# A change to a kernel

A Trainium2 kernel in raw Bass. Each change is traced through the code before it is run; then its result is given, and at the end why.

## The inputs

From the reference program:

~~~python
D_MODEL = 1024
BATCH = 1
SEQ = 1024
DEPTH = 1
DEC_BATCH = 8
DEC_SEQ = 4
PAST_LEN = 1024
PAGE_SIZE = 128
NSA_HEADS = 8
NSA_GROUPS = 2
NSA_HPG = NSA_HEADS // NSA_GROUPS
HEAD_DIM = 64
CMP_STRIDE = 16
CMP_LEN = 2 * CMP_STRIDE
CMP_HID = HEAD_DIM
SLC_BLOCK = 64
N_SEL = 16
WINDOW = 512
Q_BLOCK = 128
GLA_HEADS = 4
GLA_DK = 64
GLA_DV = 128
GLA_GATE_RANK = 16
GLA_TAU = 16.0
GLA_CHUNK = 64
D_FF = -(-8 * D_MODEL // (3 * 256)) * 256
EPS = 1e-6
NSA_Q = NSA_HEADS * HEAD_DIM
NSA_KV = 2 * NSA_GROUPS * HEAD_DIM
NSA_GATE = 3 * NSA_HEADS
GLA_QK = GLA_HEADS * GLA_DK
GLA_V = GLA_HEADS * GLA_DV
SPLIT_SIZES = (NSA_Q, NSA_KV, NSA_KV, NSA_KV, NSA_GATE, GLA_QK, GLA_QK, GLA_V, GLA_GATE_RANK, GLA_V, 2 * D_MODEL)
SPLIT_POINTS = tuple(int(s) for s in np.cumsum(SPLIT_SIZES)[:-1])
D_IN = sum(SPLIT_SIZES)
kernel_name = 'hybrid_nsa_gla_adaln_decoder_step'
~~~

The reference program's inputs, by name, type and shape:

~~~text
x_prompt: float32 [1, 1024, 1024]
x_sample: float32 [8, 4, 1024]
cache_cmp_kv: float32 [1, 80, 128, 2, 2, 64]
cache_slc_kv: float32 [1, 80, 128, 2, 2, 64]
state_win_kv: float32 [1, 8, 512, 2, 2, 64]
state_gla: float32 [1, 8, 4, 64, 128]
page_table: int32 [8, 8]
c_prompt: float32 [1, 1024]
c_sample: float32 [8, 1024]
w_ada: float32 [1, 1024, 6144]
b_ada: float32 [1, 6144]
g_pre_mix: float32 [1, 1024]
g_post_mix: float32 [1, 1024]
w_in: float32 [1, 1024, 4904]
cmp_w1_k: float32 [1, 2048, 64]
cmp_b1_k: float32 [1, 64]
cmp_w2_k: float32 [1, 64, 64]
cmp_pe_k: float32 [1, 32, 64]
cmp_w1_v: float32 [1, 2048, 64]
cmp_b1_v: float32 [1, 64]
cmp_w2_v: float32 [1, 64, 64]
cmp_pe_v: float32 [1, 32, 64]
w_gla_a2: float32 [1, 16, 256]
b_gla_a: float32 [1, 256]
gla_norm_g: float32 [1, 128]
w_nsa_o: float32 [1, 512, 1024]
w_gla_o: float32 [1, 512, 1024]
w_out: float32 [1, 1024, 1024]
g_pre_ffn: float32 [1, 1024]
g_post_ffn: float32 [1, 1024]
w_ff_gate: float32 [1, 1024, 2816]
w_ff_up: float32 [1, 1024, 2816]
w_ff_down: float32 [1, 2816, 1024]
~~~

## The kernel

This version passes the check below. Parts that the changes do not touch are left out, as marked.

~~~python
from contextlib import ExitStack
import numpy as np
import concourse.bacc as bacc
import concourse.bass as bass
from concourse import mybir
from concourse.bass_utils import run_bass_kernel_spmd
F32 = mybir.dt.float32
I32 = mybir.dt.int32
ALU = mybir.AluOpType
ACT = mybir.ActivationFunctionType
X = mybir.AxisListType.X
P = 128
D = 1024
KD = D // P
SEQ = 1024
QT = SEQ // P
NB = 8
DS = 4
ST = NB * DS
# ... lines 20 to 28 left out
HP = 4
GD = 2 * HD
GDK = 64
GDV = 128
# ... lines 33 to 37 left out
NCOND = 1 + NB
# ... lines 39 to 57 left out
Z_Q, Z_KC, Z_KS, Z_KW, Z_QG, Z_KG, Z_VC, Z_VS, Z_VW, Z_VG, ZU = 0, 4, 5, 6, 7, 9, 11, 12, 13, 14, 18
# ... lines 59 to 66 left out
def allocate(nc, ctx):
    m = Box()
    m.nc = nc
    def sb(name, shape, dt=F32):
        return ctx.enter_context(nc.sbuf_tensor(name, shape, dt))
    def sem(name):
        return nc.alloc_semaphore(name)
    m.sb, m.sem = sb, sem
    m.ps = ctx.enter_context(nc.psum_tensor("ps", [P, 8, 512], F32))
    m.ring = sb("ring", [P, SLOTS, KD, P])
# ... lines 77 to 85 left out
    m.work = m.big[:, at[4]:at[5]]
# ... lines 87 to 90 left out
    m.modT = sb("modT", [P, 48, NCOND])
    m.vecT = sb("vecT", [P, V_N])
    m.peT = sb("peT", [P, 64])
    m.ident = sb("ident", [P, P])
    m.acc = sb("acc", [P, T])
    m.agT = m.acc[0:32, :]
    m.gnT = sb("gnT", [24, ST])
    m.gates = sb("gates", [P, QT, 24])
    m.osT = sb("osT", [P, HP, ST])
# ... lines 100 to 106 stand in the diff
    z = m.zT[:, :, :].rearrange("p a b -> p (a b)")
    m.tail = z[:, Z_TAIL * T:ZU * T]
    m.vgf = m.vg[:, :, :, :].rearrange("p i h v -> p (i h v)")
    m.midw = z[:, Z_QG * T:Z_VC * T]
    m.w_in = [sem(f"weights_in_slot{i}") for i in range(SLOTS)]
    m.w_used = sem("weight_units_used")
    m.loads = [0] * SLOTS
# ... lines 114 to 117 left out
def dyn_block(w, unit):
    return w.rearrange("(k p) n -> p k n", p=P)[:, :, bass.ds(unit * P, P)]
def product(pe, out, w, rhs, first=True, last=True):
    nk = w.shape[1]
    for k in range(nk):
        ins = pe.matmul(out, w[:, k, :], rhs(k), start=first and k == 0, stop=last and k == nk - 1)
    return ins
def load_page(sp, m, I, cache, batch, j, half, out, done):
    page = sp.value_load(m.pt[0:1, bass.ds(batch * NPAGE + j, 1)], min_val=0, max_val=m.n_pool - 1)
    src = I[cache][0].rearrange("n t a g d -> n t (a g d)")[bass.ds(page, 1), :, half * GD:(half + 1) * GD]
# ... lines 128 to 139 stand in the diff
    for sec, g, plus in ((SC1, V_GPRE, 1.0), (GA1, V_GPOST, 0.0), (SC2, V_GPRE2, 1.0), (GA2, V_GPOST2, 0.0)):
        if a <= sec < b:
            v = m.modT[:, sec:sec + 8, :]
            dve.scalar_tensor_tensor(out=v, in0=v, scalar=plus, in1=col(g), op0=ALU.add, op1=ALU.mult).then_inc(step, 1)
            n += 1
    dve.wait_ge(step, n)
def first_layer_in_ring(m):
    return m.ring[:, 0:4].rearrange("p s k n -> p (s k n)").rearrange("p (t h) -> p t h", h=P)
def load_first_layer(sp, w, to, g, done):
    r = slice(64 * g, 64 * g + 64)
    sp.dma_start(to[r, :, r], w[0].rearrange("(t d) h -> d t h", d=HD)).then_inc(done, 16)
def gelu_act(act, sums, x, u, bias, r, cmp_mm, g_act, g_dve):
    act.wait_ge(cmp_mm, r + 1)
    act.activation(x, sums, ACT.Identity, bias=bias).then_inc(g_act, 1)
# ... lines 154 to 164 left out
def stage_prepare(m, I, O):
    nc, ps = m.nc, m.ps
# ... lines 167 to 179 left out
    mod_step = m.sem("modulation_steps")
# ... lines 181 to 190 left out
    NP = NB // 2
    assert 2 * 2 * NP == EARLY
    with nc.Block() as block:
        @block.sync
        def _(sp):
# ... lines 196 to 207 left out
            sp.dma_start(cr[1:NCOND, :], I["c_sample"]).then_inc(c_in, 16)
# ... lines 209 to 213 left out
            def round_(kv, it, first):
                for b in range(2):
                    if not first:
                        sp.wait_ge(page_free[b], it + NP * kv)
                    for j in range(NPAGE):
                        load_page(sp, m, I, "cache_cmp_kv", it * 2 + b, j, kv, pages[b][:, j, :], pages_in[b])
# ... lines 220 to 226 stand in the diff
            sp.wait_ge(w_set, 8)
            for g in range(2):
                load_first_layer(sp, I["cmp_w1_v"], w1[1], g, w_ok)
                sp.dma_start(m.w2[64 * g:64 * g + 64, 1, 64 * g:64 * g + 64], I["cmp_w2_v"][0]).then_inc(w_ok, 16)
            with sp.Fori(0, NP) as it:
                round_(1, it, False)
# ... lines 233 to 240 stand in the diff
            pool.wait_ge(id0, 1)
            pool.affine_select(out=m.ident[:, :], in_=m.ident[:, :], compare_op=ALU.not_equal, fill=1.0, base=0,
# ... lines 243 to 253 left out
        def _(pe):
# ... lines 255 to 259 left out
            for k in range(KD):
                ins = pe.transpose(ps[:, 6, 256 + 16 * k:256 + 16 * k + NCOND], cr[:, k * P:(k + 1) * P],
                                   m.ident[0:NCOND, 0:NCOND])
            ins.then_inc(rows_T, 1)
            pe.wait_ge(rows_out, 3)
            def turn(kv, it):
                for b in range(2):
                    pe.wait_ge(pages_in[b], it * 128 + 128 * (NP * kv + 1))
                    for j in range(NPAGE):
                        ins = pe.transpose(ps[:, 2 * b + j // 4, (j % 4) * P:(j % 4 + 1) * P], pages[b][:, j, :],
                                           m.ident[:, :])
                    ins.then_inc(page_free[b], 1)
# ... lines 272 to 278 stand in the diff
                    ins = pe.matmul(ps[:, 4, 0:2 * 63], w1[kv][:, t, :], kt[:, t % CS, :, t // CS:t // CS + 63],
                                    start=t == 0, stop=t == CL - 1)
                ins.then_inc(cmp_mm, 1)
            def outs(kv, it):
                pe.wait_ge(g_dve, it * 4 + 4 * (NP * kv + 1))
# ... lines 284 to 315 left out
        def _(act):
            act.dma_start(xs[:, 0:QT, :], I["x_prompt"][0].rearrange("(i p) d -> p i d", p=P)).then_inc(x_in, 16)
            act.dma_start(xs[0:ST, QT, :], I["x_sample"].rearrange("b s d -> (b s) d")).then_inc(x_in, 16)
            def round_(kv, it):
                for b in range(2):
                    act.wait_ge(page_free[b], it + (NP * kv + 1))
# ... lines 322 to 347 left out
            act.wait_ge(mod_step, 2)
            for g, (j, half) in enumerate(groups):
                if g % 2 == 0:
                    act.wait_ge(xT_done, g + 1)
                    act.activation(m.hT[:, j, half * 512:(half + 1) * 512], ps[:, g % 4, :], ACT.Identity,
                                   bias=m.modT[:, SH1 + j, 0:1], scale=m.modT[:, SC1 + j, 0:1]).then_inc(ev_act, 1)
        @block.vector
        def _(dve):
            dve.memset(ss, 1.0).then_inc(ms_done, 1)
# ... lines 357 to 363 stand in the diff
                dve.wait_ge(bias_mm, kv + 1)
                dve.tensor_tensor(m.cbias[:, kv:kv + 1], ps[:, 6, 400 + kv:401 + kv],
                                  m.vecT[:, V_B1K + kv:V_B1K + kv + 1], ALU.add).then_inc(bias_done, 1)
            def lay_out(kv, it):
                for b in range(2):
                    dve.wait_ge(page_free[b], it + (NP * kv + 1))
                    dve.tensor_copy(kt[:, :, b, 32:64].rearrange("p t n -> p n t"),
                                    ps[:, 2 * b + 1, :].rearrange("p (n t) -> p n t", t=CS)).then_inc(kt_done, 1)
            def write(kv, it):
                dve.wait_ge(out_mm, it + (NP * kv + 1))
# ... lines 374 to 381 left out
            for kv in range(2):
# ... lines 383 to 385 left out
                with dve.Fori(1, NP) as it:
# ... lines 387 to 389 left out
                write(kv, NP - 1)
                if kv == 0:
                    dve.wait_ge(sq_done, TT)
                    dve.tensor_scalar(ms, ss, 1.0 / D, EPS, ALU.mult, ALU.add).then_inc(ms_done, 1)
# ... lines 394 to 400 stand in the diff
                    dve.tensor_scalar(m.hT[:, j, half * 512:(half + 1) * 512], ps[:, g % 4, :],
                                      m.modT[:, SC1 + j, 0:1], m.modT[:, SH1 + j, 0:1], ALU.mult, ALU.add).then_inc(
# ... lines 403 to 406 left out
            dve.tensor_tensor(hs, pss, per_batch(m, SC1), ALU.mult).then_inc(mod_step, 1)
            dve.wait_ge(mod_step, 3)
            dve.tensor_tensor(hs, hs, per_batch(m, SH1), ALU.add)
    m.used += EARLY
    m.loads = [EARLY // 2] * 2 + [0] * 4
def per_batch(m, sec):
    return m.modT[:, sec:sec + 8, 1:NCOND].unsqueeze(3).to_broadcast([P, 8, NB, DS])
def load_query_unit(sp, m, I, u, slot):
    for g in range(2):
        sp.dma_start(m.ring[:, slot, :, g * HD:(g + 1) * HD],
                     w_block(I["w_in"][0], C_Q + (4 * g + u) * HD, n=HD)).then_inc(m.w_in[slot], 16)
def stage_project(m, I, O):
    nc, ps = m.nc, m.ps
    sgT = m.work[0:24, 0:T]
    kst = m.work[:, 1088:1088 + 2 * 512].rearrange("p (b c n) -> p b c n", b=2, c=4)
# ... lines 422 to 428 stand in the diff
    win_copied = m.sem("window_rows_copied")
    w_in = I["w_in"][0]
    narrow = m.work[:, 2400:2400 + KD * 56].rearrange("p (k n) -> p k n", n=56)
# ... lines 432 to 439 stand in the diff
            if i < QT:
# ... lines 441 to 450 left out
    stored = [16 * sum(len(stores(j)) for j in range(i % 2, i + 1, 2)) for i in range(TT)]
    with nc.Block() as block:
        @block.sync
        def _(sp):
# ... lines 455 to 470 stand in the diff
                for to, src in stores(i):
# ... lines 472 to 483 left out
        def _(pe):
            def unit(it, s):
                for n in range(NN):
                    pe.wait_ge(bank_free[3 * s + n], it + 1)
                    ins = product(pe, ps[:, 3 * s + n, 0:NW], m.ring[:, s],
                                  lambda k: m.hT[:, k, n * NW:(n + 1) * NW])
# ... lines 490 to 510 stand in the diff
                ins = product(pe, ps[0:56, n, 0:NW], narrow, lambda k: m.hT[:, k, n * NW:(n + 1) * NW])
                ins.then_inc(m.w_used if n == NN - 1 else summed, 1)
            for b in range(6):
                pe.wait_ge(bank_free[b], ZU // 2 + 1)
# ... lines 515 to 533 left out
        def ready(e, it, s, n):
            if n < NN - 1:
                e.wait_ge(summed, it * 4 + (2 * s + n + 1))
            else:
                e.wait_ge(m.w_used, it * 2 + (u0 + s + 1))
# ... lines 539 to 558 left out
        def _(dve):
            for b in (1, 3, 5):
                dve.sem_inc(bank_free[b], 1)
            with dve.Fori(0, ZU // 2) as it:
                for s, n in ((0, 1), (1, 0), (1, 2)):
# ... lines 564 to 571 stand in the diff
                dve.wait_ge(narrow_out, 3)
                dve.tensor_copy(m.agT[0:RANK, n * NW:(n + 1) * NW], ps[0:RANK, n, 0:NW]).then_inc(narrow_out, 1)
            dve.tensor_copy(m.gnT[:, :], sgT[:, SEQ:T])
            for i in range(TT):
# ... lines 576 to 581 left out
                    rows_dve, 1)
                dve.wait_ge(tposed, 3 * i + 3)
# ... lines 584 to 590 stand in the diff
    return ins
def stage_gla(m, I, O):
    nc, ps = m.nc, m.ps
    tail = m.zT[:, Z_TAIL:ZU, :].rearrange("p a b -> p (a b)")
    ogf = m.oglaT[:, :, :].rearrange("p a b -> p (a b)")
    W = m.work
# ... lines 597 to 599 left out
    S = tail[:, 0:17 * GDV].rearrange("p (c v) -> p c v", v=GDV)
# ... lines 601 to 629 left out
    sq, nrm, nrm_own, oT, ow = (m.sem("gla_squares"), m.sem("gla_rstd"), m.sem("gla_norm_steps"), m.sem("gla_transposed"),
# ... lines 631 to 634 left out
    with nc.Block() as block:
        @block.sync
        def _(sp):
# ... lines 638 to 643 left out
            for p in range(2):
# ... lines 645 to 647 left out
                sp.dma_start(O["gla_p"][0, 0].rearrange("(q h) k v -> q (h k) v", q=2)[p], S[:, 16, :]).then_inc(
# ... lines 649 to 697 left out
        def _(pe):
# ... lines 699 to 713 left out
            for p in range(2):
# ... lines 715 to 735 left out
                def sums(i):
                    for hh in range(2):
                        r = slice(64 * hh, 64 * hh + 64)
                        bank = 4 + 2 * (i % 2) + hh
# ... lines 740 to 782 left out
            for i in range(TT):
# ... lines 784 to 789 left out
                ins.then_inc(oT, 1)
        @block.scalar
        def _(act):
# ... lines 793 to 836 left out
            for i in range(TT):
                n = P if i < QT else ST
                act.wait_ge(oT, i + 1)
# ... lines 840 to 959 left out
    nc, ps = m.nc, m.ps
# ... lines 961 to 1011 left out
def stage_samples(m, I, O):
    nc, ps = m.nc, m.ps
    W, tail = m.work, m.tail
    RB = 2 * HP * DS
    BQ = P // RB
    NQ = NB // BQ
    kpg = [tail[:, 1024 * i:1024 * (i + 1)].rearrange("p (j c) -> p j c", c=GD) for i in range(2)]
    KT = [tail[:, 2048 + 1024 * i:3072 + 1024 * i] for i in range(2)]
    S = tail[:, 4096:5152]
    PT = tail[:, 5152:6304].rearrange("p (j r) -> p j r", r=P)
    V = [None, m.vgf[:, 0:4096].rearrange("p (b j c) -> p b j c", b=BQ, c=GD),
         m.midw[:, 0:2048].rearrange("p (b j c) -> p b j c", b=BQ, c=GD)]
    gateB = m.midw[:, 2048:2432].rearrange("p (k h t) -> p k h t", k=3, h=HP)
    sel = W[0:24, 0:1536].rearrange("p (k h g d) -> p k h g d", k=3, h=HP, g=2)
# ... lines 1026 to 1035 left out
    on, gt = W[:, 2400:2528], W[:, 2528:2592]
# ... lines 1037 to 1045 left out
    const_ok = m.sem("sample_masks_ready")
# ... lines 1047 to 1049 left out
    pT, pt_act, pt_dve, pv, on_ok, oT, gated = (m.sem("probabilities_turned"), m.sem("turned_by_act"),
                                                m.sem("turned_by_dve"), m.sem("values_summed"), m.sem("outputs_scaled"),
                                                m.sem("outputs_turned"), m.sem("outputs_gated"))
# ... lines 1053 to 1058 stand in the diff
        return sum(16 * (NPAGE if (j // BQ) % 2 == 0 else 1) for j in range(n % 2, n + 1, 2))
    with nc.Block() as block:
        @block.sync
        def _(sp):
            for q, br in seq:
# ... lines 1064 to 1067 left out
                for b in range(BQ):
# ... lines 1069 to 1071 left out
                    if br == 1:
                        for j in range(NPAGE):
                            load_page(sp, m, I, "cache_slc_kv", BQ * q + b, j, 0, kpg[n % 2][:, j, :], k_in[n % 2])
                            load_page(sp, m, I, "cache_slc_kv", BQ * q + b, j, 1, V[1][:, b, j, :], v_in[1])
                    else:
                        sp.dma_start(kpg[n % 2][:, 0:KJ[2], :], win[:, BQ * q + b, :, 0:GD]).then_inc(k_in[n % 2], 16)
# ... lines 1078 to 1083 stand in the diff
            pool.iota(iota, [[1, 32]], base=0, channel_multiplier=0, allow_small_or_imprecise_dtypes=True).then_inc(c_pool, 1)
            pool.iota(ints[:, 0:1], [[0, 1]], base=0, channel_multiplier=1).then_inc(c_pool, 1)
# ... lines 1086 to 1089 left out
            pool.affine_select(out=sel, in_=sel, compare_op=ALU.not_equal, fill=1.0, base=0,
                               pattern=[[-8, 3], [-1, HP], [-HP, 2], [0, HD]], channel_multiplier=1).then_inc(c_pool, 1)
            b16 = blk.rearrange("p (c t) -> p c t", t=16)
# ... lines 1093 to 1105 stand in the diff
            def turn_keys(q, br, b):
                n = kn(q, br, b)
                pe.wait_ge(k_in[n % 2], k_total(n))
                for j in range(KJ[br]):
                    ins = pe.transpose(ps[:, 3 + 2 * (n % 2) + j // 4, (j % 4) * P:(j % 4 + 1) * P], kpg[n % 2][:, j, :],
                                       m.ident[:, :])
                ins.then_inc(kT, 1)
            for r, (q, br) in enumerate(seq):
# ... lines 1114 to 1119 left out
                else:
                    turn_keys(q, br, 0)
                    for b in range(BQ):
                        n = kn(q, br, b)
                        if b + 1 < BQ:
                            turn_keys(q, br, b + 1)
                        pe.wait_ge(kt_act, n + 1)
                        if br == 1:
                            pe.wait_ge(kt_dve, BQ * q + b + 1)
                        for c in range(KJ[br] // 4):
# ... lines 1130 to 1137 stand in the diff
                pe.wait_ge(ex, r + 1)
                if r:
                    pe.wait_ge(gated, r)
                w = 63 if br == 0 else P
# ... lines 1142 to 1149 stand in the diff
                    pe.wait_ge(v_in[br], (q + 1) * 16 * BQ * (NPAGE if br == 1 else 1))
                for b in range(BQ):
                    out = ps[rows(b), 2, 0:GD]
                    if br == 0:
                        ins = pe.matmul(out, PT[0:63, 0, rows(b)], m.cvt[0:63, 1 + BQ * q + b, :], start=True, stop=True)
                    else:
                        for j in range(KJ[br]):
# ... lines 1157 to 1164 stand in the diff
                if br:
                    for b in range(BQ):
# ... lines 1167 to 1172 left out
                L = 63 if br == 0 else KJ[br] * P + ST
# ... lines 1174 to 1176 left out
                if br == 0:
                    act.activation(PT[0:63, 0, :], ps[0:63, 5, 0:P], ACT.Copy).then_inc(pt_act, 1)
                else:
                    act.activation(PT[:, 0:4, :], ps[:, 5, :].rearrange("p (j r) -> p j r", j=4), ACT.Copy).then_inc(pt_act, 1)
        @block.vector
        def _(dve):
# ... lines 1183 to 1202 left out
            for q in range(NQ):
                chain(dve.tensor_scalar(lo, bcol, float(DS), float(DS * BQ * q), ALU.mult, ALU.add))
                chain(dve.tensor_tensor(hi, lo, tcol, ALU.add))
                chain(dve.tensor_scalar(geq, iota, lo, None, ALU.is_ge))
# ... lines 1207 to 1213 stand in the diff
                    for b in range(BQ):
                        n = kn(q, br, b)
# ... lines 1216 to 1222 left out
                else:
# ... lines 1224 to 1232 left out
                    dve.tensor_reduce(nmx, S[:, 0:L], X, ALU.max, negate=True).then_inc(s_ok, 1)
                dve.wait_ge(ex, r + 1)
                chain(dve.reciprocal(rden, den))
                if br == 0:
                    dve.tensor_scalar(Pn[:, 0:63], S[:, 0:63], rden, None, ALU.mult).then_inc(r_ok, 1)
# ... lines 1238 to 1245 left out
                    chain(dve.tensor_scalar(drop, iota[:, 0:NSLC], jd, NEG, ALU.is_equal, ALU.mult))
                dve.wait_ge(pT, r + 1)
# ... lines 1248 to 1254 stand in the diff
                dve.tensor_scalar(on, ps[:, 2, 0:GD], rden, None, ALU.mult).then_inc(on_ok, 1)
                dve.wait_ge(oT, r + 1)
# ... lines 1257 to 1263 stand in the diff
                        ins = dve.tensor_tensor(to, o, gate, ALU.mult)
                    else:
                        part = gt[gr].rearrange("p (h b t) -> p h b t", h=HP, b=BQ)
                        chain(dve.tensor_tensor(part, o, gate, ALU.mult))
# ... lines 1268 to 1273 stand in the diff
    oa = tail[:, 0:4096].rearrange("p (h i g d) -> p h i g d", h=HP, i=QT, g=2)
    Qs = tail[:, 4096:6144].rearrange("p (g t) -> p g t", g=2)
    Pb = [vgf[:, 1024 * i:1024 * (i + 1)] for i in range(2)]
    PT = [vgf[:, 2048 + 512 * i:2560 + 512 * i].rearrange("p (j q) -> p j q", j=4) for i in range(4)]
# ... lines 1278 to 1286 left out
    N = len(items)
# ... lines 1288 to 1295 left out
    o_ok, own, oT = m.sem("item_output_added"), m.sem("attention_vector_chain"), m.sem("attention_turned")
# ... lines 1297 to 1301 left out
    before = lambda w: w - 2 if w >= 2 else -1
    with nc.Block() as block:
# ... lines 1304 to 1321 left out
        def _(pe):
# ... lines 1323 to 1387 left out
            for n in range(2 * HP):
# ... lines 1389 to 1394 left out
                ins.then_inc(oT, 1)
        @block.scalar
        def _(act):
# ... lines 1398 to 1438 left out
            for n in range(1, 2 * HP, 2):
                act.wait_ge(oT, n + 1)
                act.activation(m.zT[:, n // 2, (n % 2) * 512:(n % 2 + 1) * 512], ps[:, n % 4, :], ACT.Copy).then_inc(ow[1], 1)
        @block.vector
        def _(dve):
# ... lines 1444 to 1446 left out
            per = (N - 1) * 3 + 7
            step = [0]
            def chain(it, ins):
                step[0] += 1
                ins.then_inc(own, 1)
                dve.wait_ge(own, it * per + step[0])
# ... lines 1453 to 1507 left out
            for n in range(0, 2 * HP, 2):
                dve.wait_ge(oT, n + 1)
                dve.tensor_copy(m.zT[:, n // 2, (n % 2) * 512:(n % 2 + 1) * 512], ps[:, n % 4, :]).then_inc(ow[0], 1)
            dve.tensor_copy(m.zT[:, 0:HP, SEQ:T], m.osT[:, :, :]).then_inc(ow[0], 1)
def prefetch_merge(sp, m, I):
    for u in range(GH):
        sp.dma_start(m.ring[:, u], w_block(I["w_in"][0], C_RG + u * P)).then_inc(m.w_in[u], 16)
def stage_merge(m, I, O):
    nc, ps = m.nc, m.ps
    W = m.work
    gate = [[W[:, NW * (2 * s + c):NW * (2 * s + c + 1)] for c in range(2)] for s in range(2)]
    rt = [W[:, NW * (4 + b):NW * (5 + b)] for b in range(6)]
    u0, l0 = m.used, m.loads
    summed, rbank = m.sem("r_tile_summed"), [m.sem(f"r_bank_free{b}") for b in range(6)]
    r_sig, r_mul, r_ok = m.sem("r_sigmoid"), m.sem("r_silu"), m.sem("gla_gated")
    step_mm, sig, mul, bank, add = (m.sem("merge_step_summed"), m.sem("merge_sigmoids"), m.sem("merge_products"),
                                    m.sem("merge_banks_free"), m.sem("merged_written"))
    w_in, w_n, w_g = I["w_in"][0], I["w_nsa_o"][0], I["w_gla_o"][0]
    def load(sp, j, c, slot):
        inc = m.w_in[slot]
        if c < 2:
            v = w_in[:, C_MG + D * c:C_MG + D * (c + 1)].rearrange("(k p) n -> p k n", p=P)[:, :, bass.ds(j * P, P)]
            sp.dma_start(m.ring[:, slot], v).then_inc(inc, 16)
        else:
            for g in range(2):
                v = w_n.rearrange("(g h d) n -> g d h n", g=2, h=HP)[g][:, :, bass.ds(j * P, P)]
                sp.dma_start(m.ring[64 * g:64 * g + 64, slot, 0:HP, :], v).then_inc(inc, 16)
            v = w_g.rearrange("(k p) n -> p k n", p=P)[:, :, bass.ds(j * P, P)]
            sp.dma_start(m.ring[:, slot, HP:KD, :], v).then_inc(inc, 16)
    with nc.Block() as block:
        @block.sync
        def _(sp):
            for j in range(2):
                for c in range(3):
                    slot = 3 * j + c
                    if slot < GH:
                        sp.wait_ge(m.w_used, u0 + slot + 1)
                    load(sp, j, c, slot)
            with sp.Fori(1, KD // 2) as it:
                for jj in range(2):
                    sp.wait_ge(m.w_used, it * 6 + (u0 + GH + 3 * (jj - 1)))
                    for c in range(3):
                        load(sp, it * 2 + jj, c, 3 * jj + c)
            for s in range(2):
                sp.wait_ge(m.w_used, u0 + GH + 3 * (KD - 2) + s + 1)
                sp.dma_start(m.ring[:, s], w_block(I["w_out"][0], s * P)).then_inc(m.w_in[s], 16)
        @block.tensor
        def _(pe):
            for u in range(GH):
                pe.wait_ge(m.w_in[u], 16 * (l0[u] + 1))
# ... lines 1558 to 1564 left out
                ins.then_inc(m.w_used, 1)
# ... lines 1566 to 1569 left out
            with pe.Fori(0, KD // 2) as it:
                for jj in range(2):
                    for c in range(3):
                        k = 3 if c == 2 else 1
                        pe.wait_ge(m.w_in[3 * jj + c], it * (16 * k) + 16 * (l1[3 * jj + c] + k))
                    for n in range(NN):
# ... lines 1576 to 1578 left out
                        pe.wait_ge(bank, it * 6 + (t + 1))
# ... lines 1580 to 1583 left out
                        if n == NN - 1:
                            for x in last:
                                x.then_inc(m.w_used, 1)
                            ins.then_inc(m.w_used, 1)
                        else:
                            ins.then_inc(step_mm, 1)
        def ready(e, it, jj, n):
            if n < NN - 1:
                e.wait_ge(step_mm, it * 4 + (2 * jj + n + 1))
            else:
                e.wait_ge(m.w_used, it * 6 + (u0 + GH + 3 * jj + 3))
        def r_ready(e, u, n):
            if n < NN - 1:
                e.wait_ge(summed, 2 * u + n + 1)
            else:
                e.wait_ge(m.w_used, u0 + u + 1)
# ... lines 1600 to 1617 left out
        def _(dve):
# ... lines 1619 to 1623 left out
            dve.sem_inc(bank, 2)
            with dve.Fori(0, KD // 2) as it:
                for t in range(6):
# ... lines 1627 to 1631 left out
                    ins.then_inc(bank, 1)
        @block.gpsimd
        def _(pool):
# ... lines 1635 to 1641 left out
            with pool.Fori(0, KD // 2) as it:
                for jj in range(2):
                    for n in range(NN):
                        t = 3 * jj + n
                        pool.wait_ge(mul, it * 6 + (t + 1))
                        pool.wait_ge(bank, it * 6 + (t + 3))
# ... lines 1648 to 1650 left out
    m.loads = [l0[s] + (s < GH) + (3 if s % 3 == 2 else 1) * KD // 2 for s in range(SLOTS)]
def stage_mix(m, I, O):
    nc, ps = m.nc, m.ps
    u0, l0 = m.used, m.loads
# ... lines 1655 to 1662 left out
    x_in, summed, bank = m.sem("x_rows_in"), m.sem("mix_tile_summed"), [m.sem(f"mix_bank_free{b}") for b in range(6)]
# ... lines 1664 to 1668 left out
    with nc.Block() as block:
        @block.sync
        def _(sp):
            sp.dma_start(xr, I["x_prompt"][0].rearrange("(i p) d -> p i d", p=P)).then_inc(x_in, 16)
            sp.dma_start(xs, I["x_sample"].rearrange("b s d -> (b s) d")).then_inc(x_in, 16)
            with sp.Fori(1, KD // 2) as it:
                for s in range(2):
                    sp.wait_ge(m.w_used, it * 2 + (u0 + s - 1))
                    sp.dma_start(m.ring[:, s], dyn_block(I["w_out"][0], it * 2 + s)).then_inc(m.w_in[s], 16)
            for hh in range(2):
                for c, w in enumerate(("w_ff_gate", "w_ff_up")):
                    sp.dma_start(m.ring[:, 2 + 2 * hh + c], w_block(I[w][0], hh * P)).then_inc(m.w_in[2 + 2 * hh + c], 16)
# ... lines 1681 to 1701 left out
        def _(pe):
            with pe.Fori(0, KD // 2) as it:
                for s in range(2):
                    pe.wait_ge(m.w_in[s], it * 16 + 16 * (l0[s] + 1))
                    for n in range(NN):
                        pe.wait_ge(bank[3 * s + n], it + 1)
# ... lines 1708 to 1710 left out
                    ins.then_inc(m.w_used, 1)
            pe.wait_ge(pre, 1)
            pe.wait_ge(acc_ok, 2 + 3 * KD)
            for b in range(3):
                pe.wait_ge(bank[b], KD // 2 + 1)
# ... lines 1716 to 1718 left out
            for b in range(3, 6):
                pe.wait_ge(bank[b], KD // 2 + 1)
# ... lines 1721 to 1736 left out
        def _(act):
            with act.Fori(0, KD // 2) as it:
                for t in range(6):
# ... lines 1740 to 1742 left out
                    else:
                        act.wait_ge(m.w_used, it * 2 + (u0 + s + 1))
# ... lines 1745 to 1757 left out
            for g, (h, k) in enumerate(groups):
                v = m.hT[:, k, 512 * h:512 * (h + 1)]
                act.wait_ge(n_ok, g + 1)
                act.activation(v, v, ACT.Identity, scale=m.modT[:, SC2 + k, 0:1], bias=m.modT[:, SH2 + k, 0:1]).then_inc(
                    h_ok, 1)
        @block.vector
        def _(dve):
# ... lines 1765 to 1776 left out
            for b in range(6):
                dve.sem_inc(bank[b], 1)
            with dve.Fori(0, KD // 2) as it:
                for t in range(6):
                    s, n = t // 3, t % 3
                    dve.wait_ge(sq_ok, it * 6 + (t + 1))
                    dve.tensor_copy(m.x2T[:, bass.ds(it * 2 + s, 1), n * NW:(n + 1) * NW], ps[:, t:t + 1, 0:NW]).then_inc(
# ... lines 1784 to 1819 left out
    m.loads = [l0[s] + (KD // 2 if s < 2 else 0) for s in range(SLOTS)]
def stage_ffn_up(m, I, O):
    nc, ps = m.nc, m.ps
    u0, l0 = m.used, m.loads
# ... lines 1824 to 1826 left out
    bank = m.sem("hidden_banks_free")
    IT = KF // 2
    with nc.Block() as block:
        @block.sync
        def _(sp):
            with sp.Fori(1, IT) as it:
                for hh in range(2):
                    for c, w in enumerate(("w_ff_gate", "w_ff_up")):
                        slot = 2 + 2 * hh + c
                        sp.wait_ge(m.w_used, it * 4 + (u0 + 2 * hh + c - 3))
                        sp.dma_start(m.ring[:, slot], dyn_block(I[w][0], it * 2 + hh)).then_inc(m.w_in[slot], 16)
            for u in range(2):
                for c in range(3):
                    slot = 3 * u + c
                    if slot >= 2:
                        sp.wait_ge(m.w_used, u0 + 2 * KF - 4 + slot - 2 + 1)
                    load_down(sp, m, I, u, c, slot)
        @block.tensor
        def _(pe):
            with pe.Fori(0, IT) as it:
                for hh in range(2):
                    for c in range(2):
                        pe.wait_ge(m.w_in[2 + 2 * hh + c], it * 16 + 16 * (l0[2 + 2 * hh + c] + 1))
                    for n in range(NN):
                        t = 3 * hh + n
                        pe.wait_ge(bank, it * 6 + (t + 1))
# ... lines 1853 to 1856 left out
                        else:
                            for x in last:
                                x.then_inc(m.w_used, 1)
        @block.scalar
        def _(act):
            with act.Fori(0, IT) as it:
                for hh in range(2):
                    for n in range(NN):
                        if n < NN - 1:
                            act.wait_ge(step_mm, it * 4 + (2 * hh + n + 1))
                        else:
                            act.wait_ge(m.w_used, it * 4 + (u0 + 2 * hh + 2))
                        act.activation(sg[3 * hh + n], ps[:, 2 * n, 0:NW], ACT.Sigmoid).then_inc(sig, 1)
        @block.vector
        def _(dve):
            dve.sem_inc(bank, 3)
            with dve.Fori(0, IT) as it:
                for hh in range(2):
                    for n in range(NN):
# ... lines 1876 to 1879 left out
                        dve.tensor_tensor(m.guT[:, bass.ds(it * 2 + hh, 1), n * NW:(n + 1) * NW],
                                          sg[t].unsqueeze(1), ps[:, 2 * n + 1:2 * n + 2, 0:NW], ALU.mult).then_inc(bank, 1)
    m.used += 2 * KF
    m.loads = [l0[s] + (IT if s >= 2 else 0) for s in range(SLOTS)]
DOWN = [(0, 8), (8, 16), (16, KF)]
def load_down(sp, m, I, u, c, slot):
    a, b = DOWN[c]
    v = I["w_ff_down"][0].rearrange("(k p) n -> p k n", p=P)[:, a:b, bass.ds(u * P, P)]
    sp.dma_start(m.ring[:, slot, 0:b - a, :], v).then_inc(m.w_in[slot], 16)
def stage_ffn_down(m, I, O):
    nc, ps = m.nc, m.ps
    u0, l0 = m.used, m.loads
# ... lines 1892 to 1896 left out
    summed, bank = m.sem("f_tile_summed"), [m.sem(f"f_bank_free{b}") for b in range(6)]
# ... lines 1898 to 1902 left out
    with nc.Block() as block:
        @block.sync
        def _(sp):
            with sp.Fori(1, KD // 2) as it:
                for u in range(2):
                    for c in range(3):
                        sp.wait_ge(m.w_used, it * 6 + (u0 + 3 * u + c - 5))
# ... lines 1910 to 1932 left out
        def _(pe):
            with pe.Fori(0, KD // 2) as it:
                for s in range(2):
                    for c, (a, b) in enumerate(DOWN):
                        pe.wait_ge(m.w_in[3 * s + c], it * 16 + 16 * (l0[3 * s + c] + 1))
# ... lines 1938 to 2027 left out
def build(nc, I, O, probe=None, upto=len(STAGES)):
# ... lines 2029 to 2038 left out
    arrays, I, O = {}, {}, {}
# ... lines 2040 to 2042 left out
        I[name] = nc.dram_tensor("in_" + name, a.shape, mybir.dt.from_np(a.dtype), kind="ExternalInput").ap()
# ... lines 2044 to 2048 left out
~~~

## The check

Each version is built for the chip and then run in the instruction-level simulator with its race detector on. The run must end, and the outputs must be finite and agree with the reference within bounds. A version can fail by a data race, a semaphore race, a deadlock, NaN or inf, wrong values, a read of memory that it has not written, or a refusal by the build. The simulator fills memory that was never written with NaN and refuses most reads of bytes that still belong to an earlier tile.

## Change 1, to the kernel above

~~~diff
--- before.py
+++ after.py
@@ -100,7 +100,7 @@
     m.pt = sb("page_ids", [1, NB * NPAGE], I32)
     m.w2 = sb("compress_w2", [P, 2, P])
     m.cbias = sb("compress_bias", [P, 2])
-    m.cT = m.work[:, 2200:2200 + KD * 16].rearrange("p (k c) -> p k c", c=16)
+    m.cT = sb("conditions", [P, KD, NCOND])
     held = m.ring[:, 4:6].rearrange("p s k n -> p (s k n)")
     m.ckT = held[:, 0:(1 + NB) * 64].rearrange("p (b n) -> p b n", n=64)
     m.cvt = held[0:64, 576:576 + (1 + NB) * GD].rearrange("p (b n) -> p b n", n=GD)
@@ -128,12 +128,12 @@
     sp.dma_start(out, src.rearrange("o t c -> t (o c)")).then_inc(done, 16)
 EARLY = 16
 LATER = 48 - EARLY
-def load_ada_unit(sp, m, I, unit, slot):
-    sp.dma_start(m.ring[:, slot], dyn_block(I["w_ada"][0], unit)).then_inc(m.w_in[slot], 16)
-def modulation(m, dve, bank, a, b, step):
+def load_ada_unit(e, m, I, unit, slot, done):
+    e.dma_start(m.ring[:, slot], dyn_block(I["w_ada"][0], unit)).then_inc(done, 16)
+def modulation(m, dve, sums, a, b, step):
     def col(v, n=8):
         return m.vecT[:, v:v + n].unsqueeze(2).to_broadcast([P, n, NCOND])
-    dve.tensor_tensor(m.modT[:, a:b, :], bank[:, a * NCOND:b * NCOND].rearrange("p (u c) -> p u c", c=NCOND),
+    dve.tensor_tensor(m.modT[:, a:b, :], sums.rearrange("p (u c) -> p u c", c=NCOND),
                       col(V_BADA + a, b - a), ALU.add).then_inc(step, 1)
     dve.wait_ge(step, 1)
     n = 1
@@ -220,7 +220,7 @@
                 for s in range(2):
                     if not first:
                         sp.wait_ge(m.w_used, it * 2 + (2 * NP * kv + s - 1))
-                    load_ada_unit(sp, m, I, it * 2 + (2 * NP * kv + s), s)
+                    load_ada_unit(sp, m, I, it * 2 + (2 * NP * kv + s), s, m.w_in[s])
             round_(0, 0, True)
             with sp.Fori(1, NP) as it:
                 round_(0, it, False)
@@ -233,8 +233,6 @@
             for s in range(2):
                 sp.wait_ge(m.w_used, EARLY - 2 + s + 1)
                 load_query_unit(sp, m, I, s, s)
-            for s in range(2):
-                load_ada_unit(sp, m, I, EARLY + s, 2 + s)
         @block.gpsimd
         def _(pool):
             pool.memset(m.ident[:, :], 0.0).then_inc(id0, 1)
@@ -272,7 +270,7 @@
                 for s in range(2):
                     pe.wait_ge(m.w_in[s], it * 16 + 16 * (NP * kv + 1))
                     product(pe, ps[:, 7, bass.ds((it * 2 + (2 * NP * kv + s)) * NCOND, NCOND)], m.ring[:, s],
-                            lambda k: m.cT[:, k, 0:NCOND]).then_inc(m.w_used, 1)
+                            lambda k: m.cT[:, k, :]).then_inc(m.w_used, 1)
             def sums(kv, it):
                 pe.wait_ge(kt_done, it * 4 + 4 * (NP * kv + 1))
                 for t in range(CL):
@@ -357,7 +355,7 @@
             dve.wait_ge(rows_T, 1)
             dve.tensor_copy(m.vecT[:, :], ps[:, 6, 0:V_N]).then_inc(rows_out, 1)
             dve.tensor_copy(m.peT[:, :], ps[:, 6, 128:192]).then_inc(rows_out, 1)
-            dve.tensor_copy(m.cT[:, :, 0:NCOND],
+            dve.tensor_copy(m.cT[:, :, :],
                             ps[:, 6, 256:384].rearrange("p (k c) -> p k c", c=16)[:, :, 0:NCOND]).then_inc(rows_out, 1)
             dve.wait_ge(rows_out, 3)
             def bias(kv):
@@ -394,7 +392,7 @@
                     dve.wait_ge(ms_done, 2)
                     dve.reciprocal(rec, ms).then_inc(ms_done, 1)
             dve.wait_ge(m.w_used, EARLY)
-            modulation(m, dve, ps[:, 7], 0, EARLY, mod_step)
+            modulation(m, dve, ps[:, 7, 0:EARLY * NCOND], 0, EARLY, mod_step)
             for g, (j, half) in enumerate(groups):
                 if g % 2 == 1:
                     dve.wait_ge(xT_done, g + 1)
@@ -422,7 +420,6 @@
     summed = m.sem("z_tile_summed")
     bank_free = [m.sem(f"z_bank_free{b}") for b in range(6)]
     narrow_pad, narrow_in, narrow_out = m.sem("narrow_columns_padded"), m.sem("narrow_in"), m.sem("narrow_written")
-    ada_used, mod_step = m.sem("modulation_units_used"), m.sem("rest_of_modulation_steps")
     ones_set = m.sem("gate_ones_set")
     tposed, rows_act, rows_dve = m.sem("z_tiles_transposed"), m.sem("rows_by_act"), m.sem("rows_by_dve")
     rows_out = [m.sem("even_rows_stored"), m.sem("odd_rows_stored")]
@@ -432,8 +429,6 @@
     u0, l0 = m.used, m.loads
     QU, ZO = 4, ZU - 4
     cols = z_columns()
-    def later(u):
-        return [u] if u < QU else [QU + 2 * (u - QU) + c for c in range(2)]
     def stores(i):
         n = P if i < QT else ST
         def rows(name, half):
@@ -455,16 +450,12 @@
             sp.wait_ge(narrow_pad, 1)
             sp.dma_start(narrow[:, :, 0:RANK], w_block(w_in, C_AG, n=RANK)).then_inc(narrow_in, 16)
             sp.dma_start(narrow[:, :, 32:56], w_block(w_in, C_GN, n=24)).then_inc(narrow_in, 16)
-            for u in range(2, ZU + 2):
+            for u in range(2, ZU):
                 sp.wait_ge(m.w_used, u0 + u - 1)
                 if u < QU:
                     load_query_unit(sp, m, I, u, u % 2)
-                elif u < ZU:
+                else:
                     sp.dma_start(m.ring[:, u % 2], w_block(w_in, cols[u - QU])).then_inc(m.w_in[u % 2], 16)
-                for j in later(u - 2):
-                    if j + 2 < LATER:
-                        sp.wait_ge(ada_used, j + 1)
-                        load_ada_unit(sp, m, I, EARLY + j + 2, 2 + j % 2)
             for i in range(TT):
                 sp.wait_ge(rows_act, i + 1)
                 sp.wait_ge(rows_dve, 2 * i + 2)
@@ -490,21 +481,14 @@
                     if n < NN - 1:
                         ins.then_inc(summed, 1)
                 return ins
-            def ada(it, per, j):
-                pe.wait_ge(m.w_in[2 + j % 2], it * (8 * per) + 16 * (l0[2 + j % 2] + j // 2 + 1))
-                product(pe, ps[:, 7, bass.ds((it * per + (EARLY + j)) * NCOND, NCOND)], m.ring[:, 2 + j % 2],
-                        lambda k: m.cT[:, k, 0:NCOND]).then_inc(ada_used, 1)
             with pe.Fori(0, QU // 2) as it:
                 for s in range(2):
                     pe.wait_ge(m.w_in[s], it * 32 + 16 * (l0[s] + 2))
                     unit(it, s).then_inc(m.w_used, 1)
-                    ada(it, 2, s)
             with pe.Fori(0, ZO // 2) as it:
                 for s in range(2):
                     pe.wait_ge(m.w_in[s], it * 16 + 16 * (l0[s] + QU + 1))
                     unit(it + QU // 2, s).then_inc(m.w_used, 1)
-                    for c in range(2):
-                        ada(it, 4, QU + 2 * s + c)
             pe.wait_ge(narrow_in, 32)
             for n in range(NN):
                 pe.wait_ge(bank_free[n], ZU // 2 + 1)
@@ -564,8 +548,6 @@
                     ready(dve, it, s, n)
                     dve.tensor_copy(m.zT[:, bass.ds(it * 2 + s, 1), n * NW:(n + 1) * NW],
                                     ps[:, 3 * s + n:3 * s + n + 1, 0:NW]).then_inc(bank_free[3 * s + n], 1)
-            dve.wait_ge(ada_used, LATER)
-            modulation(m, dve, ps[:, 7], EARLY, 48, mod_step)
             dve.wait_ge(ones_set, 1)
             for n in range(NN):
                 ready(dve, ZU // 2, 0, n)
@@ -584,7 +566,7 @@
                 dve.tensor_copy(m.vg[0:n, i], ps[0:n, b + 2, :].rearrange("p (c n) -> p c n", c=4)).then_inc(
                     rows_dve, 1)
     m.used += ZU + 1
-    m.loads = [l0[0] + QU + ZO // 2, l0[1] + QU + ZO // 2, l0[2] + LATER // 2, l0[3] + LATER // 2] + l0[4:]
+    m.loads = [l0[0] + QU + ZO // 2, l0[1] + QU + ZO // 2] + l0[2:]
 def keep(pool, done, ap, pattern, base, mult):
     ins = pool.affine_select(out=ap, in_=ap, compare_op=ALU.is_ge, fill=0.0, base=base, pattern=pattern,
                              channel_multiplier=mult)
@@ -1053,6 +1035,11 @@
     seq = [(q, br) for q in range(NQ) for br in range(3)]
     win = I["state_win_kv"][0].rearrange("b (j p) a g d -> p b j (a g d)", p=P)
     KJ = [0, NPAGE, WIN // P]
+    ada_used, mod_step = m.sem("modulation_units_used"), m.sem("rest_of_modulation_steps")
+    ada_in = [m.sem(f"modulation_unit_in_slot{s}") for s in range(4)]
+    mod = ps[:, 7, 0:LATER * NCOND]
+    ADA = [4, [2, 3, 3], [1, 1, 1], [1, 1, 1]]
+    assert ADA[0] + NQ * sum(map(sum, ADA[1:])) == LATER
     def kn(q, br, b):
         return q * 2 * BQ + (br - 1) * BQ + b
     def k_total(n):
@@ -1078,6 +1065,8 @@
                         sp.dma_start(V[2][:, b], win[:, BQ * q + b, :, GD:2 * GD]).then_inc(v_in[2], 16)
         @block.gpsimd
         def _(pool):
+            for s in range(4):
+                load_ada_unit(pool, m, I, EARLY + s, s, ada_in[s])
             pool.memset(sel, 0.0).then_inc(c_pool, 1)
             pool.memset(Qf, 0.0).then_inc(c_pool, 1)
             pool.memset(blk, 1.0).then_inc(c_pool, 1)
@@ -1093,13 +1082,25 @@
             keep(pool, None, b16, [[-16, 8], [0, 16]], 0, 1).then_inc(c_pool, 1)
             pool.wait_ge(c_pool, 10)
             keep(pool, None, b16, [[16, 8], [0, 16]], 15, -1).then_inc(c_pool, 1)
+            with pool.Fori(1, LATER // 4) as it:
+                for s in range(4):
+                    pool.wait_ge(ada_used, it * 4 + (s - 3))
+                    load_ada_unit(pool, m, I, it * 4 + (EARLY + s), s, ada_in[s])
         @block.tensor
         def _(pe):
+            units = iter(range(LATER))
+            def ada(n):
+                for _ in range(n):
+                    j = next(units)
+                    pe.wait_ge(ada_in[j % 4], 16 * (j // 4 + 1))
+                    product(pe, mod[:, j * NCOND:(j + 1) * NCOND], m.ring[:, j % 4], lambda k: m.cT[:, k, :]).then_inc(
+                        ada_used, 1)
+            ada(ADA[0])
             pe.wait_ge(c_pool, 11)
             for k in range(3):
                 for h in range(HP):
                     c = (k * HP + h) * ST
-                    ins = pe.matmul(ps[:, 7, c:c + ST], sel[:, k, h].rearrange("p g d -> p (g d)"), m.gnT[:, :],
+                    ins = pe.matmul(ps[:, 0, c:c + ST], sel[:, k, h].rearrange("p g d -> p (g d)"), m.gnT[:, :],
                                     start=True, stop=True)
             ins.then_inc(gates_mm, 1)
             pe.wait_ge(const_ok, 1)
@@ -1130,8 +1131,11 @@
                             ins = pe.matmul(ps[rows(b), c, :], qcols(b), KT[n % 2][:, 512 * c:512 * (c + 1)], start=True,
                                             stop=True)
                         ins.then_inc(k_mm, 1)
+                    if r:
+                        pe.wait_ge(gated, r)
                     pe.matmul(ps[:, 2, 0:ST], Qf[:, q * P:(q + 1) * P], m.zT[:, Z_KS + br - 1, SEQ:T], start=True,
                               stop=True).then_inc(s_mm, 1)
+                ada(ADA[1][br])
                 if br == 0:
                     pe.wait_ge(r_ok, q + 1)
                     pe.matmul(ps[:, 1, 0:63], HS, Pn[:, 0:63], start=True, stop=True).then_inc(i_mm, 1)
@@ -1142,8 +1146,9 @@
                 for j in range(max(KJ[br], 1)):
                     ins = pe.transpose(ps[0:w, 5 + j // 4, (j % 4) * P:(j % 4 + 1) * P], S[:, j * P:j * P + w], m.ident[:, :])
                 if br:
-                    ins = pe.transpose(ps[0:ST, 7, 0:P], S[:, KJ[br] * P:KJ[br] * P + ST], m.ident[:, :])
+                    ins = pe.transpose(ps[0:ST, 2, P:2 * P], S[:, KJ[br] * P:KJ[br] * P + ST], m.ident[:, :])
                 ins.then_inc(pT, 1)
+                ada(ADA[2][br])
                 pe.wait_ge(pt_act, r + 1)
                 pe.wait_ge(pt_dve, r + 1)
                 if br:
@@ -1157,8 +1162,9 @@
                             pe.matmul(out, PT[:, j, rows(b)], V[br][:, b, j, :], start=j == 0, stop=False)
                         ins = pe.matmul(out, PT[0:ST, 8, rows(b)], m.vtm[0:ST, QT, br - 1, :], start=False, stop=True)
                 ins.then_inc(pv, 1)
+                ada(ADA[3][br])
                 pe.wait_ge(on_ok, r + 1)
-                pe.transpose(ps[:, 7, P:2 * P], on, m.ident[:, :]).then_inc(oT, 1)
+                pe.transpose(ps[:, 2, 2 * P:3 * P], on, m.ident[:, :]).then_inc(oT, 1)
         @block.scalar
         def _(act):
             for r, (q, br) in enumerate(seq):
@@ -1207,7 +1213,7 @@
                 chain(dve.scalar_tensor_tensor(out=newm[:, q], in0=iota, scalar=hi, in1=geq, op0=ALU.is_le, op1=ALU.mult))
                 chain(dve.tensor_scalar(newm[:, q], newm[:, q], -1.0, -NEG, ALU.add, ALU.mult))
             dve.wait_ge(gates_mm, 1)
-            dve.tensor_copy(gateB, ps[:, 7, 0:384].rearrange("p (k h t) -> p k h t", k=3, h=HP)).then_inc(const_ok, 1)
+            dve.tensor_copy(gateB, ps[:, 0, 0:384].rearrange("p (k h t) -> p k h t", k=3, h=HP)).then_inc(const_ok, 1)
             for r, (q, br) in enumerate(seq):
                 L = 63 if br == 0 else KJ[br] * P + ST
                 if br == 1:
@@ -1248,7 +1254,7 @@
                 if br == 1:
                     dve.tensor_copy(PT[:, 4:8, :], ps[:, 6, :].rearrange("p (j r) -> p j r", j=4))
                 if br:
-                    dve.tensor_copy(PT[0:ST, 8, :], ps[0:ST, 7, 0:P]).then_inc(pt_dve, 1)
+                    dve.tensor_copy(PT[0:ST, 8, :], ps[0:ST, 2, P:2 * P]).then_inc(pt_dve, 1)
                 else:
                     dve.sem_inc(pt_dve, 1)
                 dve.wait_ge(pv, r + 1)
@@ -1257,7 +1263,7 @@
                 toks = slice(BQ * DS * q, BQ * DS * (q + 1))
                 for g in range(2):
                     gr = slice(64 * g, 64 * g + 64)
-                    o = ps[gr, 7, P:2 * P].rearrange("p (b g h t) -> p g h b t", b=BQ, g=2, h=HP)[:, g]
+                    o = ps[gr, 2, 2 * P:3 * P].rearrange("p (b g h t) -> p g h b t", b=BQ, g=2, h=HP)[:, g]
                     gate = gateB[gr, br, :, toks].rearrange("p h (b t) -> p h b t", t=DS)
                     to = m.osT[gr, :, toks].rearrange("p h (b t) -> p h b t", t=DS)
                     if br == 0:
@@ -1268,6 +1274,8 @@
                         ins = dve.tensor_tensor(to, to, part, ALU.add)
                 ins.then_inc(gated, 1)
                 dve.wait_ge(gated, r + 1)
+            dve.wait_ge(ada_used, LATER)
+            modulation(m, dve, mod, EARLY, 48, mod_step)
 def stage_attention(m, I, O):
     nc, ps = m.nc, m.ps
     W, tail, vgf = m.work, m.tail, m.vgf
~~~

### Trace

1. The hunks in order.
 - `m.cT` moves from `m.work` columns 2200 on to its own tensor `[P, KD, NCOND]`.
 - `load_ada_unit` takes an engine and a semaphore; `modulation` takes the sums slice.
 - Prepare: the call sites follow the new signatures, and the two loads into slots 2 and 3 go.
 - Project: `later`, `ada`, `ada_used`, `mod_step`, the DVE modulation and two load trips go; `m.loads` changes.
 - Samples: new `ada_used`, `mod_step`, `ada_in[4]`, `mod` (bank 7, columns 0:288), `ADA`; Pool loads; PE `ada(n)` calls.
 - Gate sums go from bank 7 to bank 0; turned new-key probabilities from bank 7 to bank 2 `[P:2P]`; turned outputs from bank 7 to bank 2 `[2P:3P]`; a new `gated` wait before the new-key scores; DVE modulation at the end.

2. `m.cT`. NCOND = 9, so each partition grows by 8*9*4 = 288 bytes, small. Written whole by `dve.tensor_copy(m.cT[:, :, :], ...[:, :, 0:NCOND])`: `[P,8,9]` on both sides, from bank 6 where each `pe.transpose` wrote 9 columns at stride 16. The later reader is `lambda k: m.cT[:, k, :]`, `[P,9]`. Could the old home have been overwritten before the samples? It could, since stages between prepare and the samples use `m.work`; a tensor of its own ends that question. Every byte read is written in prepare.

3. Prepare and the weight counts. `load_ada_unit(sp, ..., s, m.w_in[s])` raises the same semaphore as before. `modulation(..., ps[:, 7, 0:EARLY * NCOND], ...)` is columns 0:144, 16 units, equal to the old slice for a = 0. The dropped loads raised `w_in[2]` and `w_in[3]`; prepare still ends with `[EARLY // 2] * 2 + [0] * 4`, and project now ends with `l0[2:]`, zero for those slots. Merge waits `16 * (l0[u] + 1)` = 16 for u = 2, and its own prefetch supplies 16. Before, slots 2 and 3 received 32/2 = 16 units each, exactly `LATER // 2`. Counts agree.

4. Project. The sync loop now ends at u = ZU-1 = 17. For u = 2 the wait is `u0 + 1`, slot 0; for u = 17, `u0 + 16`, slot 1, the previous user of that slot being unit 15, the sixteenth. The trips for 18 and 19 carried only modulation loads. PE waits `it * 32 + 16 * (l0[s] + 2)` for two DMAs per query unit, then `16 * (l0[s] + QU + 1)`: slot 0 gets 2 units of 2 DMAs = 4 = QU. Does something left need the removed `dve.wait_ge(ada_used, LATER)`? The narrow copies follow `ready(...)`, which waits on `summed` and `w_used`. Closed.

5. Pool loads. Units 16..19 go to slots 0..3 first, raising `ada_in[s]` by 16. In the loop, it = 1, s = 0 waits `ada_used >= 1`, the use of unit 0 in slot 0; it = 4, s = 2 waits 15, the use of j = 14, slot 2; it = 7, s = 3 waits 28, j = 27, slot 3. Each load therefore follows the matmuls that read its slot. PE waits `ada_in[j % 4]` at `16 * (j // 4 + 1)`: j = 0 gives 16, j = 14 gives 64, j = 31 gives 128 = 8 loads. One load per slot is in flight, so the Trainium skill's warning (DMA page) that two DMAs sharing a semaphore can satisfy a wait early does not apply. A plain fp32 copy from Pool is legal.

6. Are ring slots 0..3 free here? `m.ckT` and `m.cvt` lie in slots 4 and 5. Visible sample buffers lie in `tail`, `vgf`, `midw` and `W`. `prefetch_merge` fills slots 0..3, and the place that calls it is left out, as are the callers of `first_layer_in_ring` after prepare. The printed sync body of samples shows no ring load. No conflict can be shown.

7. Deadlock. `ADA[0]` = 4; per q the sums are 8 + 3 + 3 = 14, twice 28, total 32 = LATER. PE's `ada(4)` needs only Pool's first four DMAs, issued before any Pool wait. `c_pool` 11 follows on Pool; the reload loop then waits only for `ada_used`, already 4. PE's later `ada` waits need Pool alone. Closed.

8. The new `pe.wait_ge(gated, r)`. Round r-1 on DVE ends by raising `gated` to r after `oT` r, and PE issued that transpose at the end of its round r-1. DVE comes to round r's key copies only afterwards, so PE's preceding `kt_dve` wait already lies behind it. No cycle.

9. Bank 2 through round r = 1 (br = 1).
 - PE waits `gated` 1, then writes columns 0:32; the previous DVE read of `[2P:3P]` is over.
 - `ada` writes bank 7.
 - PE waits `ex` 2, which follows the DVE work producing S (itself left out), then turns S into `[P:2P]`.
 - DVE copies it and raises `pt_dve` to 2; PE waits 2 before the value matmuls into `[0:GD]`, so the read and the write of one bank do not meet.
 - DVE scales into `on`, raises `on_ok`; PE waits 2 before the transpose into `[2P:3P]`; DVE waits `oT` 2.
 Meanwhile PE's only work between waits is `ada` on bank 7. For br = 0 (r = 3), the `if r: pe.wait_ge(gated, r)` before the S transposes precedes the value write to bank 2. The score lines of that branch are left out.

10. Does a start flag destroy anything? The PSUM page of the Trainium skill says the first-matmul flag clears bits over the bank, not data. Value groups per `rows(b)` occupy separate 32-partition quadrants (RB = 2*4*4 = 32), each finished or alone there; the turned columns have been read by then. In bank 7 each `product` of 8 matmuls closes before the next begins, so sums already there stay.

11. Bank 0 gates: 384 columns fit in 512. DVE copies and raises `const_ok`; PE waits 1 before the rounds. Bank 7 has no other visible user left, and DVE reads it only after `ada_used` 32.

12. Final modulation: `mod` is 288 = 32*9 columns onto `modT[:, 16:48]`, bias from `V_BADA + 16`, steps on a fresh semaphore: 1 plus three sections. The sections' visible readers (`SC2`, `SH2` in mix) come in later stages, behind the end of this block.

13. Weighing. No fault is shown. The riskiest new access is the sharing of bank 2 by scores, turned probabilities, values and turned outputs; `pe.wait_ge(gated, r)`, with `pt_dve` and `on_ok`, closes it. What stays open is unseen use of ring slots 0..3 or bank 7. A pass is forecast.

Verdict before the run: it passes the check (chance of passing: 82 in 100).

### Result

The version passed the check.

## Why change 1 passed

A near version failed with a data race:

~~~text
PsumBankConflict: PSUM bank conflict (core 0): DVE READ(ps) and the earlier PE WRITE(ps) both use PSUM bank 2, partitions 0-31, and nothing orders them: the earlier instruction is PE instruction #1753 and engine DVE is only synchronized with PE instructions through #1745.
Prior Instruction I-5816 :  PE Matmult out=[dt.float32@ps_set+1215:[[4096, 128], [1, 9]]] in=[dt.float32@conditions_set+63:[[72, 128], [1, 9]], dt.float32@ring_set+3968:[[6144, 128], [1, 128]]] start_tensor_calc=False stop_tensor_calc=True tile_size=(128, 128) tile_position=(0, 0)  update:S[modulation_units_used]++1
[cut]
~~~

From that version to this one (the hunks that bear on the fault; 2 others are left out):

~~~diff
--- before.py
+++ after.py
@@ -1038,5 +1038,5 @@
     ada_used, mod_step = m.sem("modulation_units_used"), m.sem("rest_of_modulation_steps")
     ada_in = [m.sem(f"modulation_unit_in_slot{s}") for s in range(4)]
-    mod = ps[:, 2, P:P + LATER * NCOND]
+    mod = ps[:, 7, 0:LATER * NCOND]
     ADA = [4, [2, 3, 3], [1, 1, 1], [1, 1, 1]]
     assert ADA[0] + NQ * sum(map(sum, ADA[1:])) == LATER
@@ -1132,4 +1132,6 @@
                                             stop=True)
                         ins.then_inc(k_mm, 1)
+                    if r:
+                        pe.wait_ge(gated, r)
                     pe.matmul(ps[:, 2, 0:ST], Qf[:, q * P:(q + 1) * P], m.zT[:, Z_KS + br - 1, SEQ:T], start=True,
                               stop=True).then_inc(s_mm, 1)
@@ -1145,5 +1147,5 @@
                     ins = pe.transpose(ps[0:w, 5 + j // 4, (j % 4) * P:(j % 4 + 1) * P], S[:, j * P:j * P + w], m.ident[:, :])
                 if br:
-                    ins = pe.transpose(ps[0:ST, 7, 0:P], S[:, KJ[br] * P:KJ[br] * P + ST], m.ident[:, :])
+                    ins = pe.transpose(ps[0:ST, 2, P:2 * P], S[:, KJ[br] * P:KJ[br] * P + ST], m.ident[:, :])
                 ins.then_inc(pT, 1)
                 ada(ADA[2][br])
@@ -1163,5 +1165,5 @@
                 ada(ADA[3][br])
                 pe.wait_ge(on_ok, r + 1)
-                pe.transpose(ps[:, 7, P:2 * P], on, m.ident[:, :]).then_inc(oT, 1)
+                pe.transpose(ps[:, 2, 2 * P:3 * P], on, m.ident[:, :]).then_inc(oT, 1)
         @block.scalar
         def _(act):
@@ -1253,5 +1255,5 @@
                     dve.tensor_copy(PT[:, 4:8, :], ps[:, 6, :].rearrange("p (j r) -> p j r", j=4))
                 if br:
-                    dve.tensor_copy(PT[0:ST, 8, :], ps[0:ST, 7, 0:P]).then_inc(pt_dve, 1)
+                    dve.tensor_copy(PT[0:ST, 8, :], ps[0:ST, 2, P:2 * P]).then_inc(pt_dve, 1)
                 else:
                     dve.sem_inc(pt_dve, 1)
@@ -1262,5 +1264,5 @@
                 for g in range(2):
                     gr = slice(64 * g, 64 * g + 64)
-                    o = ps[gr, 7, P:2 * P].rearrange("p (b g h t) -> p g h b t", b=BQ, g=2, h=HP)[:, g]
+                    o = ps[gr, 2, 2 * P:3 * P].rearrange("p (b g h t) -> p g h b t", b=BQ, g=2, h=HP)[:, g]
                     gate = gateB[gr, br, :, toks].rearrange("p h (b t) -> p h b t", t=DS)
                     to = m.osT[gr, :, toks].rearrange("p h (b t) -> p h b t", t=DS)
~~~

The easiest place to break is the unit slipped between the summed values and their read. `ins.then_inc(pv, 1)` releases DVE to run `dve.tensor_scalar(on, ps[:, 2, 0:GD], rden, ...)`, while PE goes straight into `ada(ADA[3][br])`, and only afterwards waits `on_ok`. That is safe because `mod = ps[:, 7, 0:LATER * NCOND]` lies in a different bank from the read.

The near version had `mod = ps[:, 2, P:P + LATER * NCOND]`. Its message names a PE write at offset 1215 = 2*512 + 128 + 63, so column 63 = 7*9, unit j = 7, with ring slot 3. Units 0 to 3 come first and round 0 takes 2 + 1 + 1, so j = 7 is that `ada(ADA[3][br])`. PE #1753 is eight matmuls past #1745, where DVE was synchronized: one `product`. The message names only a bank 2 read, but the instruction before that product is the one that raises `pv`, and between its `pv` and `oT` waits DVE reads bank 2 only in the `on` scaling. Disjoint columns do not help: the message, and the PSUM page of the Trainium skill, go by bank and 32-partition quadrant.

Bank 7 is clear of other use in the rounds because turned probabilities and outputs moved to bank 2. There `pe.wait_ge(gated, r)` orders the next new-key scores after DVE's read of `o`. In branch 2 no `kt_dve` wait stands before those scores. That wait's removal is not run.

On a chip. No chip run of this version is shown, and a pass in the simulator leaves that open.

The trace in hindsight. The forecast was right. Step 9 decided it: PE's work between the value sums and `on_ok` is `ada` in bank 7. Step 13 credits `gated`, `pt_dve` and `on_ok`, and leaves out that bank choice.

Step 4: the trips "for 18 and 19 carried only modulation loads" is false for 19. `later(17)` gives 30 and 31, and `j + 2 < LATER` fails for both, so it loaded nothing.

Step 7: `ada_used`, "already 4": Pool does not wait for PE before its loop, so 4 is not assured there; the waits themselves still hold.

Step 8: "PE's preceding kt_dve wait already lies behind it" holds for br = 1 only; in br = 2 PE waits `kt_act` alone. No cycle follows either way.

Steps 3, 6, 9 and 12 lean on left-out lines. The pass settles, for the simulator, the doubts about ring slots 0 to 3 and bank 7.

To carry over. When extra matmuls are slotted between a PE signal and the wait that follows it, check that their PSUM bank is not the one the signalled engine is about to read; disjoint columns of that bank are not enough.
